# A change to a kernel

A Trainium2 kernel in raw Bass. Each change is traced through the code before it is run; then its result is given, and at the end why.

## The inputs

From the reference program:

~~~python
D_MODEL = 1024
BATCH = 1
SEQ = 256
DEPTH = 2
CTX_LEN = 256
GRID_W = 64
HEAD_DIM = 64
ROPE_THETA = 10000.0
EPS = 1e-6
NEG_INF = -1e30
D_FF = 2816
N_BRANCH = 4
BRANCH_W = 256
WA_Q_HEADS = 4
WA_KV_HEADS = 2
WA_WINDOW = 128
WA_BLOCK = 128
NA_HEADS = 4
NA_ROWS = 8
NA_COLS = 16
NA_QCOLS = 16
NA_KCOLS = 32
GA_Q_HEADS = 4
GA_KV_HEADS = 2
GA_BLOCK = 128
SSM_HEADS = 4
SSM_HEAD_DIM = 64
SSM_GROUPS = 2
SSM_STATE = 128
SSM_CONV = 5
SSM_CHUNK = 128
SSM_INNER = SSM_HEADS * SSM_HEAD_DIM
SSM_CONV_CH = SSM_INNER + 2 * SSM_GROUPS * SSM_STATE
IN_SIZES = (WA_Q_HEADS * HEAD_DIM, WA_KV_HEADS * HEAD_DIM, WA_KV_HEADS * HEAD_DIM,
            NA_HEADS * HEAD_DIM, NA_HEADS * HEAD_DIM, NA_HEADS * HEAD_DIM,
            GA_Q_HEADS * HEAD_DIM, GA_KV_HEADS * HEAD_DIM, GA_KV_HEADS * HEAD_DIM,
            SSM_INNER, SSM_CONV_CH, 2 * SSM_HEADS,
            N_BRANCH * D_MODEL)
kernel_name = 'hybrid_flow_backbone'
~~~

The reference program's inputs, by name, type and shape:

~~~text
x: float32 [1, 256, 1024]
c: float32 [1, 1024]
ctx: float32 [1, 256, 1024]
c_ctx: float32 [1024]
w_mod: float32 [2, 1024, 9216]
b_mod: float32 [2, 9216]
norm_ffn1: float32 [2, 1024]
ffn1_w_gate: float32 [2, 1024, 2816]
ffn1_w_up: float32 [2, 1024, 2816]
ffn1_w_down: float32 [2, 2816, 1024]
norm_mix: float32 [2, 1024]
w_in: float32 [2, 1024, 6920]
b_gate: float32 [2, 4096]
attn_sink: float32 [2, 4]
na_rpb: float32 [2, 4, 15, 31]
qk_norm_q: float32 [2, 64]
qk_norm_k: float32 [2, 64]
ssm_conv_w: float32 [2, 5, 768]
ssm_conv_b: float32 [2, 768]
ssm_dt_bias: float32 [2, 2, 4]
ssm_a_log: float32 [2, 2, 4]
ssm_d: float32 [2, 4]
ssm_norm: float32 [2, 256]
w_branch: float32 [2, 4, 256, 1024]
w_out: float32 [2, 1024, 1024]
norm_ffn2: float32 [2, 1024]
ffn2_w_gate: float32 [2, 1024, 2816]
ffn2_w_up: float32 [2, 1024, 2816]
ffn2_w_down: float32 [2, 2816, 1024]
final_norm: float32 [1024]
~~~

## The kernel

This version passes the check below. Parts that the changes do not touch are left out, as marked.

~~~python
# ... lines 1 to 4 stand in the diff
F32 = mybir.dt.float32
F32R = mybir.dt.float32r
ALU = mybir.AluOpType
ACT = mybir.ActivationFunctionType
AX_X = mybir.AxisListType.X
P = 128
LAYERS = 2
D = 1024
DC = D // P
LAT, CTX = 256, 256
TOK = LAT + CTX
# ... lines 16 to 20 left out
SCALE = HD ** -0.5
# ... lines 22 to 26 left out
MOD_CHUNKS = 9 * DC
AQ, AK, AV, BQ, BK, BV, CQ, CK, CV, Z, XS, SB_, SC_ = 0, 2, 3, 4, 6, 8, 10, 12, 13, 14, 16, 18, 20
# ... lines 29 to 93 left out
class Signal:
# ... lines 95 to 97 left out
    def done(self, ins, step=None):
        ins.then_inc(self.sem, self.by)
        self.count += self.by
        self.values[self.name, step] = self.count
    def mark(self, step):
        self.values[self.name, step] = self.count
    def wait(self, eng, step):
        eng.wait_ge(self.sem, self.values.get((self.name, step), self.by))
class Unit:
    def __init__(self, kind, rows, dmas):
        self.kind, self.rows, self.dmas = kind, rows, dmas
SLOTS = 4
SLOT_ROWS = 8
PARTS = [(0, 8), (8, 8), (16, 6)]
MOD_FIRST = 16
# ... lines 113 to 123 stand in the diff
        first[name] = len(units)
        units.extend(Unit(kind, rows, dmas) for _ in range(n))
    for l in range(LAYERS):
        if l == 0:
            stage("mod", MOD_FIRST, "mod", DC)
        for ffn in (1, 2):
            if ffn == 2:
                stage(("in", l), IN_CHUNKS, "product", DC)
                stage(("gates", l), EARLY, "product", DC)
                for d in range(DC):
                    if d + AHEAD < DC:
                        stage(("gate", l, d + AHEAD), 1, "product", DC)
                    stage(("branch", l, d), 1, "product", DC)
                stage(("out", l), DC, "product", DC)
# ... lines 138 to 145 stand in the diff
    for u, unit in enumerate(units):
        unit.slot = u % SLOTS
        count[unit.slot] += 16 * unit.dmas
        unit.loaded = count[unit.slot]
        unit.product = products
        products += unit.kind == "product"
    return units, first
def build(nc, values, x, c, ctx_tokens, c_ctx, w_mod, b_mod, norm_ffn1, ffn1_w_gate, ffn1_w_up, ffn1_w_down,
# ... lines 154 to 156 left out
    units, first = plan_units()
    product_units = [u for u, unit in enumerate(units) if unit.kind == "product"]
    ffn_weights = {1: (ffn1_w_gate, ffn1_w_up, ffn1_w_down), 2: (ffn2_w_gate, ffn2_w_up, ffn2_w_down)}
    with ExitStack() as ctx:
        def sb(name, shape, dt=F32, where=ctx):
            return where.enter_context(nc.sbuf_tensor(name, shape, dt))
        def signal(name, by=1):
            return Signal(nc, ctx, name, values, by)
        X = sb("X", [P, DC, TOK])
# ... lines 166 to 175 left out
        cact = sb("cact", [P, DC, 32])
        mod_row = sb("mod_row", [P, TOK])
        mod = sb("mod", [P, MOD_CHUNKS, 2])
# ... lines 179 to 182 left out
        spread_odd = sb("spread_odd", [P, 2, TOK])
        gstage = sb("gstage", [P, 2, TOK])
# ... lines 185 to 191 left out
        gatev = sb("gatev", [P, 3, DC, 2])
# ... lines 193 to 203 left out
        wdt_hi = sb("wdt_hi", [P, DC, 8], F32R)
        wdt_lo = sb("wdt_lo", [P, DC, 8], F32R)
# ... lines 206 to 211 stand in the diff
                K = sb("K", [P, 14, TOK], F32, mixer)
                v_tok = sb("v_tok", [P, 4, 4 * P], F32, mixer)
# ... lines 214 to 225 left out
        cum_rows = nc.dram_tensor("cum_rows", (LAYERS, 8, TOK), F32, kind="Internal").ap()
        gate_rows = nc.dram_tensor("gate_rows", (LAYERS, STORED, P, TOK), F32, kind="Internal").ap()
        mod_rows = nc.dram_tensor("mod_rows", (LAYERS, 2, 4, MOD_CHUNKS * P), F32, kind="Internal").ap()
        bank = [ctx.enter_context(nc.psum_tensor(f"bank{b}", [P, TOK], F32)) for b in range(8)]
        def const(name):
            lo, hi = CONST_COLS[name]
            return cst[:, lo:hi]
        def chunk(c):
            return Q[:, QCHUNKS.index(c)] if c in QCHUNKS else K[:, KCHUNKS.index(c)]
        loaded = [ctx.enter_context(nc.semaphore(f"loaded{s}")) for s in range(SLOTS)]
        unit_done = ctx.enter_context(nc.semaphore("unit_done"))
# ... lines 237 to 241 left out
        inner_hi_made = ctx.enter_context(nc.semaphore("inner_hi_made"))
        inner_lo_made = ctx.enter_context(nc.semaphore("inner_lo_made"))
# ... lines 244 to 249 stand in the diff
        const_loads = signal("const_loads", 16)
        cond_loads = signal("cond_loads", 16)
# ... lines 252 to 259 left out
        vectors = signal("vectors")
# ... lines 261 to 294 left out
        merged = signal("merged")
# ... lines 296 to 301 left out
        y_made = signal("y_made")
# ... lines 303 to 327 left out
        def gates_at(last_layer, t):
            per = 2 if last_layer else 1
# ... lines 330 to 339 left out
        def gate_bank(idx, n):
            at = (idx % 2) * LAT if n == LAT else 0
# ... lines 342 to 375 left out
        TURN_AT = 5
        def next_norm(l, name):
# ... lines 378 to 381 left out
            if name == (2, 2):
                return ((l + 1, 1), TOK) if l + 1 < LAYERS else (("final", 0), LAT)
            return None, 0
        n_roots = {next_norm(l, name)[0]: 3 * l + i for l in range(LAYERS) for i, name in enumerate([(1, 2), "out", (2, 2)])}
# ... lines 386 to 394 stand in the diff
                v = w[l].rearrange("(c p) n -> p c n", p=P)
                if rows is not None:
                    v = v[:, row0:row0 + rows, :]
                return v[:, :, bass.ds(col, P)]
            def load(u, i, per, *sources):
                unit = units[u]
                if u >= SLOTS or not isinstance(i, int):
                    old = units[u - SLOTS + per[0]]
                    if old.kind == "mod":
                        sp.wait_ge(unit_done, u - SLOTS + 1 + i * per[0])
                    else:
                        sp.wait_ge(lo_made, old.product - per[1] + 1 + i * per[1])
                for rows, src in sources:
                    sp.dma_start(raw[unit.slot][:, rows[0]:rows[1], :], src).then_inc(loaded[unit.slot], 16)
            def stage(u0, n, source):
                for j in range(SLOTS):
                    load(u0 + j, 0, (0, 0), *source(j))
                turns = (n - SLOTS) // SLOTS
# ... lines 413 to 420 left out
            for l in range(LAYERS):
                if l == 0:
                    stage(first["mod"], MOD_FIRST, lambda j: [((0, DC), columns(w_mod, 0, j * P))])
                for ffn in (1, 2):
                    wg, wu, wd = ffn_weights[ffn]
                    if ffn == 2:
# ... lines 427 to 432 left out
                        for d in range(DC):
                            if d + AHEAD < DC:
                                gate_load(first["gate", l, d + AHEAD], 3, d + AHEAD)
                            load(first["branch", l, d], 0, (0, 0),
                                 ((0, DC), w_branch[l].rearrange("k (c p) n -> p (k c) n", p=P)[:, :, d * P:(d + 1) * P]))
# ... lines 438 to 456 stand in the diff
                out_stored.done(sp.dma_start(out[0, t * P:(t + 1) * P, :], out_rows[:, t, :]), t)
            out_stored.wait(sp, 1)
        def split_hi(act, n, i=0, per=(0, 0)):
            if n >= len(product_units):
                return
            unit = units[product_units[n]]
            act.wait_ge(loaded[unit.slot], unit.loaded + i * (16 * unit.dmas * per[0] // SLOTS))
            if n >= 2:
                act.wait_ge(hi_used, n - 1 + i * per[1])
                act.wait_ge(lo_made, n - 1 + i * per[1])
            act.activation(w_hi[n % 2][:, 0:unit.rows, :], raw[unit.slot][:, 0:unit.rows, :], ACT.Copy).then_inc(hi_made, 1)
        def split_lo(dve, n, i=0, per=(0, 0)):
# ... lines 469 to 471 left out
            dve.wait_ge(hi_made, n + 1 + i * per[1])
            if n >= 2:
                dve.wait_ge(unit_done, product_units[n - 2] + 1 + i * per[0])
            dve.tensor_tensor(w_lo[n % 2][:, 0:unit.rows, :], raw[unit.slot][:, 0:unit.rows, :],
                              w_hi[n % 2][:, 0:unit.rows, :].bitcast(F32), ALU.subtract).then_inc(lo_made, 1)
        def turns(eng, n_turns, body):
            body(0)
            if n_turns > 2:
                with eng.Fori(1, n_turns - 1) as i:
# ... lines 481 to 499 stand in the diff
                unit = units[u]
                s = unit.product % 2
                pe.wait_ge(hi_made, unit.product + 1 + i * per[1])
                for psum, row0, rows, rhs, before in terms:
                    for k in range(rows):
                        if before:
                            before(k)
                        hi, lo = rhs(k)
                        pe.matmul(psum, w_hi[s][:, row0 + k, :], hi, start=(k == 0), stop=False)
                        mm = pe.matmul(psum, w_hi[s][:, row0 + k, :], lo, start=False, stop=False)
                mm.then_inc(hi_used, 1)
                pe.wait_ge(lo_made, unit.product + 1 + i * per[1])
                for psum, row0, rows, rhs, _ in terms:
                    for k in range(rows):
                        mm = pe.matmul(psum, w_lo[s][:, row0 + k, :], rhs(k)[0], start=False, stop=(k == rows - 1))
                mm.then_inc(unit_done, 1)
            def hi_pass(u, psum, n):
                unit = units[u]
                s = unit.product % 2
                pe.wait_ge(hi_made, unit.product + 1)
# ... lines 520 to 523 left out
            def lo_pass(u, psum, n):
                unit = units[u]
                s = unit.product % 2
                pe.wait_ge(lo_made, unit.product + 1)
                for k in range(DC):
                    mm = pe.matmul(psum, w_lo[s][:, k, :], h_hi[:, k, 0:n], start=False, stop=(k == DC - 1))
                mm.then_inc(unit_done, 1)
            def branch_product(l, d, n):
# ... lines 532 to 534 left out
                pe.wait_ge(hi_made, unit.product + 1)
                pe.wait_ge(lo_made, unit.product + 1)
                if d > 0 and d != 6:
                    merged.wait(pe, (l, d - 1 if d < 7 else 5))
                for k in range(4):
                    psum = branch_bank(d, k)[:, 0:n]
                    for c in range(2):
                        if d == 0:
                            y_made.wait(pe, (l, 2 * k + c))
                        row = w_hi[s][:, 2 * k + c, :]
# ... lines 545 to 552 left out
                mm.then_inc(unit_done, 1)
            def first_pair(a, b, n, key, between=None):
                for u, i, per in (a, b):
                    pe.wait_ge(lo_made, units[u].product + 1 + i * per[1])
                for step in range(DC + 2):
                    for which, ((u, _, _), k) in enumerate(((a, step), (b, step - 2))):
                        if not 0 <= k < DC:
                            continue
                        if which == 0:
                            h_made.wait(pe, (*key, k))
                        s = units[u].product % 2
                        psum, hi, lo = bank[which][:, 0:n], h_hi[:, k, 0:n], h_lo[:, k, 0:n]
                        pe.matmul(psum, w_hi[s][:, k, :], hi, start=(k == 0), stop=False)
                        mm = pe.matmul(psum, w_hi[s][:, k, :], lo, start=False, stop=False)
                        if k == DC - 1:
                            mm.then_inc(hi_used, 1)
                        mm = pe.matmul(psum, w_lo[s][:, k, :], hi, start=False, stop=(k == DC - 1))
                        if k == DC - 1:
                            mm.then_inc(unit_done, 1)
                            if which == 0 and between:
                                between()
            def h_rhs(n):
                return lambda k: (h_hi[:, k, 0:n], h_lo[:, k, 0:n])
# ... lines 576 to 581 left out
            def modulation(u, i, per, j, m):
                unit = units[u]
                pe.wait_ge(loaded[unit.slot], unit.loaded + i * (16 * per[0] // SLOTS))
                if j == 0 and m is not None:
                    pe.wait_ge(mod_copied, m)
                for k in range(DC):
                    rows = slice(32 * (k % 4), 32 * (k % 4) + 32)
                    mm = pe.matmul(bank[7][rows, j * P:(j + 1) * P], cact[:, k, :], raw[unit.slot][:, k, :],
                                   start=(k < 4), stop=(k >= 4))
                mm.then_inc(unit_done, 1)
            def turn_modulation(l, portion):
# ... lines 593 to 636 stand in the diff
                u0, a0 = first["down", l, ffn, part], add_first[l, (ffn, part)]
                rows = PARTS[part][1]
                last = inner_first[l, ffn, part] + rows
                for d in range(DC):
                    if a0 + d >= 2:
# ... lines 642 to 647 stand in the diff
                    n = in_tokens(l, NORMED[i])
                    if i > 0:
                        act_read.wait(pe, (l, "qk", i - 1))
                    squares.wait(pe, (l, "qk", i))
                    mm = pe.matmul(bank[5][:, 0:n], const("blockones"), wa[:, i % 2, 0:n], start=True, stop=True)
                elif step == "rope":
# ... lines 654 to 656 left out
                    if c in NORMED:
                        prepared.wait(pe, (l, "qk", NORMED.index(c)))
# ... lines 659 to 717 left out
            for l in range(LAYERS):
# ... lines 719 to 741 left out
                for pos, c in enumerate(IN_ORDER):
                    if pos >= 4:
                        projected.wait(pe, (l, IN_ORDER[pos - 4]))
                    if pos == 0:
                        const_loads.wait(pe, "all")
                        pe.wait_ge(inner_made, inner_first[l, 1, 2] + PARTS[2][1])
# ... lines 748 to 780 left out
                def mix(job):
                    br, i, st, _ = tasks[2 * job]
# ... lines 783 to 847 left out
                for d in range(DC):
                    pe.wait_ge(added, a0 + d - 1)
                    if d == 0:
                        merged.wait(pe, (l, 6))
                    product(u0 + d, 0, (0, 0), (bank[4 + d % 2][:, 0:n], 0, DC, h_rhs(n),
                                                (lambda k: h_made.wait(pe, (l, "merged", k))) if d == 0 else None))
# ... lines 854 to 866 left out
        def _(act):
# ... lines 868 to 871 left out
            def root(key, psum_signal, step, psum, dst, scale):
                psum_signal.wait(act, step)
# ... lines 874 to 880 stand in the diff
                        cols = slice(st * LAT, (st + 1) * LAT)
                        ins = act.activation(h_hi[:, k, cols], wa[:, k % 2, cols], ACT.Identity,
                                             bias=mod[:, 3 * mod_i * DC + k, st:st + 1])
                    h_hi_made.done(ins, (l, which, k))
# ... lines 885 to 902 stand in the diff
                        if j % 2 == 1:
                            act.wait_ge(inner_made, i * 2 + (c + 1))
                            act.activation(inner_hi[:, bass.ds(i * 2 + j // 2, 1), 0:n], wb[:, (j // 2) % 2:(j // 2) % 2 + 1, 0:n],
                                           ACT.Copy).then_inc(inner_hi_made, 1)
                turns(act, PARTS[part][1] // 2, body)
            def copy_modulation(done, m):
                act.wait_ge(unit_done, done)
                if not (isinstance(m, int) and m == 0):
                    act.wait_ge(mod_stored, m * 32)
                act.activation(mod_row[:, :], bank[7][:, :], ACT.Copy).then_inc(mod_copied, 1)
# ... lines 913 to 973 left out
            for l in range(LAYERS):
                last_layer = l == LAYERS - 1
                if l == 0:
                    for i in range(MOD_FIRST // 4):
                        copy_modulation(first["mod"] + 4 + i * 4, i)
                        if i == 1:
                            pe_start.wait(act, "packs")
# ... lines 981 to 1003 left out
                for pos, c in enumerate(IN_ORDER):
                    n = in_tokens(l, c)
                    split_hi(act, units[u0 + pos].product + 2)
                    act.wait_ge(unit_done, u0 + pos + 1)
# ... lines 1008 to 1023 left out
                def open_gate(idx, written, psum):
                    k, d = idx // DC, idx % DC
                    act.wait_ge(unit_done, written + 1)
# ... lines 1027 to 1030 left out
                    else:
# ... lines 1032 to 1035 left out
                        if d >= 4:
                            merged.wait(act, (l, d - 4))
# ... lines 1038 to 1078 left out
                def store_y(job):
                    br, i, st, _ = tasks[2 * job]
# ... lines 1081 to 1119 left out
                def split_merged(k):
                    merged.wait(act, (l, k))
                    if k == 0:
                        act.wait_ge(unit_done, first["gate", l, DC - 1] + 1)
# ... lines 1124 to 1139 left out
            for t in range(2):
                for half in range(2):
                    pe_start.wait(act, ("out", t, half))
                    ins = act.activation(out_rows[:, t, half * 512:(half + 1) * 512], bank[2 * t + half][:, :], ACT.Copy)
                    start_copied.done(ins, ("out", t))
        @block.vector
        def _(dve):
# ... lines 1147 to 1161 left out
            def norm_block(l, which, n, mod_i):
# ... lines 1163 to 1165 left out
                for k in range(DC + 1):
                    if k < DC:
# ... lines 1168 to 1170 left out
                        for st in streams(n):
                            cols = slice(st * LAT, (st + 1) * LAT)
                            ins = dve.scalar_tensor_tensor(out=wa[:, k % 2, cols], in0=X[:, k, cols], scalar=gain[:, mod_i, k, st:st + 1],
                                                           in1=rstd[:, cols], op0=ALU.mult, op1=ALU.mult)
                        normed.done(ins, (l, which, k))
                    if k >= 1:
# ... lines 1177 to 1179 left out
                        for st in streams(n):
                            cols = slice(st * LAT, (st + 1) * LAT)
                            ins = dve.scalar_tensor_tensor(out=h_lo[:, j, cols], in0=wa[:, j % 2, cols],
                                                           scalar=mod[:, 3 * mod_i * DC + j, st:st + 1],
                                                           in1=h_hi[:, j, cols].bitcast(F32), op0=ALU.add, op1=ALU.subtract)
                        h_made.done(ins, (l, which, j))
# ... lines 1186 to 1201 stand in the diff
                            dve.tensor_tensor(wb[:, b, 0:n], bank[j][:, 0:n], wa[:, b, 0:n], ALU.mult).then_inc(inner_made, 1)
                        if j % 2 == 1:
                            dve.wait_ge(inner_hi_made, i * 2 + (c + 1))
                            at_chunk = bass.ds(i * 2 + j // 2, 1)
                            dve.tensor_tensor(inner_lo[:, at_chunk, 0:n], wb[:, b:b + 1, 0:n],
                                              inner_hi[:, at_chunk, 0:n].bitcast(F32), ALU.subtract).then_inc(inner_lo_made, 1)
                turns(dve, PARTS[part][1] // 2, body)
            def add_block(l, name, u0, n, gate_i):
                norm_key, norm_n = next_norm(l, name)
                for d in range(DC):
                    split_lo(dve, units[u0 + d].product + 2)
                    if norm_key and d > 0:
                        add_square(norm_key, norm_n, d - 1)
                    for args in next_modulation(l, name, d):
                        modulation_vectors(*args)
                    dve.wait_ge(unit_done, u0 + d + 1)
                    for st in streams(n):
                        cols = slice(st * LAT, (st + 1) * LAT)
                        ins = dve.scalar_tensor_tensor(out=X[:, d, cols], in0=bank[4 + d % 2][:, cols], scalar=gatev[:, gate_i, d, st:st + 1],
# ... lines 1221 to 1240 stand in the diff
                if step in ("v", "rope", "x", "tok", "cum", "tot", "cumtok"):
                    prep_done.wait(dve, (l, step, i))
                if step == "conv":
# ... lines 1244 to 1247 left out
                    acc = wb[:, i % 2, 0:nn].rearrange("p (s t) -> p s t", t=LAT)
                    for j in range(CONV):
                        src = padded[i % 2][:, 0:nn // LAT, j:j + LAT]
                        w = vec2[:, l, V_CONVW + 6 * j + i:V_CONVW + 6 * j + i + 1]
                        if j == 0:
                            ins = dve.tensor_scalar(acc, src, w, None, ALU.mult)
                        else:
                            ins = dve.scalar_tensor_tensor(out=acc, in0=src, scalar=w, in1=acc, op0=ALU.mult, op1=ALU.add)
# ... lines 1256 to 1293 left out
                elif step == "cumtok":
                    link(dve.tensor_scalar(nct[:, :, :], bank[4][:, 0:32].rearrange("p (t r) -> p t r", t=4), -1.0, None, ALU.mult))
                    for j in range(2):
                        ins = dve.tensor_tensor(tct[:, j, :], tot[:, :], nct[:, 2 + j, :], ALU.add)
                    prepared.done(ins, (l, "cumtok", 0))
            start_loads.wait(dve, "all")
            for l in range(LAYERS):
                for g in range(2):
                    for half in range(2):
                        rows = slice(half * HD, (half + 1) * HD)
                        head = 4 * l + 2 * g + half
                        ins = dve.tensor_copy(skip_w[rows, l, g:g + 1], skip_all[rows, head:head + 1])
            link(ins)
            for l in range(LAYERS):
# ... lines 1308 to 1324 left out
                for i in range(2):
                    ins = dve.memset(padded[i][:, :, 0:2], 0.0)
                    ins = dve.memset(padded[i][:, :, 2 + LAT:4 + LAT], 0.0)
# ... lines 1328 to 1337 left out
                def bound(t):
                    br, i, st, qt = tasks[t]
                    nk = TOK if st == 0 else CTX
                    for hh in range(2):
# ... lines 1342 to 1348 left out
                        if br == 0:
                            ins = dve.tensor_scalar(smax[:, s, 1:2], smax[:, s, 0:1], sink8[:, h:h + 1], -SCALE, ALU.max, ALU.mult)
# ... lines 1351 to 1431 left out
                for d in range(DC):
# ... lines 1433 to 1436 left out
                    for k in range(4):
                        gate = (gate_slot(d, k) if k < 3 else last_gate(d))[:, 0:nq]
                        if k < 3:
                            branch_done.wait(dve, (l, d, k))
                        else:
                            dve.wait_ge(unit_done, first["branch", l, d] + 1)
# ... lines 1443 to 1445 left out
                    for k in range(1, 4):
                        merging.wait(dve, (l, d, k))
                        ins = dve.tensor_tensor(Q[:, d, 0:nq], Q[:, d, 0:nq], (gate_slot(d, k) if k < 3 else last_gate(d))[:, 0:nq], ALU.add)
# ... lines 1449 to 1466 left out
        def _(pool):
# ... lines 1468 to 1470 left out
            cleared.done(pool.memset(cact[:, :, :], 0.0), "all")
            def store_modulation(l, chunk0, m):
# ... lines 1473 to 1487 stand in the diff
                layer_loads.done(pool.dma_start(sink8[:, :], attn_sink[l:l + 1, :].to_broadcast([P, 4])))
                layer_loads.done(pool.dma_start(dtv[:, 0:1], ssm_dt_bias[l].rearrange("a (b o) -> (a b) o", o=1)))
                layer_loads.done(pool.dma_start(dtv[:, 1:2], ssm_a_log[l].rearrange("a (b o) -> (a b) o", o=1)))
                layer_loads.done(pool.dma_start(wdt_raw[:, :, :], w_in[l].rearrange("(c p) n -> p c n", p=P)[:, :, DT_COL:GATE_COL]), l)
            def neighbourhood_bias(l):
                const_loads.wait(pool, "all")
                if l == 0:
                    rows_written.wait(pool, "all")
                else:
                    merged.wait(pool, (l - 1, 7))
                for h in range(4):
                    for qr in range(ROWS):
                        t, a = qr // 2, qr % 2
                        src = bass.AP(bias_rows.tensor, bias_rows[l, h, ROWS - 1 - qr, 0, NA_COLS - 1:NA_COLS].offset,
                                      [[P - 1, GRID_W], [GRID_W * P, ROWS], [1, GRID_W]])
                        bias_loads.done(pool.dma_start(
                            nbias[a * GRID_W:(a + 1) * GRID_W, h, t, :].rearrange("p (r c) -> p r c", r=ROWS), src), l)
                bias_loads.wait(pool, l)
                tiles = [(h, t) for h in range(4) for t in range(2)]
                for h, t in tiles:
                    pool_chain.done(pool.tensor_tensor(nbias[:, h, t, :], nbias[:, h, t, :], const("nvalid"), ALU.mult), (l, h, t))
                for h, t in tiles:
                    pool_chain.wait(pool, (l, h, t))
                    bias_ready.done(pool.tensor_tensor(nbias[:, h, t, :], nbias[:, h, t, :], const("nneg"), ALU.add), l)
            def mixer_transfers(l):
                n = tokens(l, "q")
                tasks = attention_tasks(l == LAYERS - 1)
                for i in (1, 0):
                    prepared.wait(pool, (l, "rope", ROTATED.index(SWAPPED[i])))
# ... lines 1517 to 1522 left out
                def spread_rows(g):
                    for hh in range(2):
                        for r in range(2):
                            row = cum_rows[l, 4 * r + 2 * g + hh, 0:1]
# ... lines 1527 to 1536 left out
                for d in range(DC):
                    if d == 0:
                        bounded.wait(pool, (l, 2 * len(tasks) // 3 - 1, 1))
                    elif d == 1:
                        turned.wait(pool, (l, len(tasks) - 1, 1))
                    else:
                        merged.wait(pool, (l, d - 2))
                    for k in range(3):
                        gates_loaded[d % 2].done(pool.dma_start(gate_slot(d, k)[:, 0:n], gate_rows[l, k * DC + d, :, 0:n]), (l, d))
# ... lines 1546 to 1572 stand in the diff
        'norm_mix', 'w_in', 'b_gate', 'attn_sink', 'na_rpb', 'qk_norm_q', 'qk_norm_k', 'ssm_conv_w', 'ssm_conv_b',
        'ssm_dt_bias', 'ssm_a_log', 'ssm_d', 'ssm_norm', 'w_branch', 'w_out', 'norm_ffn2', 'ffn2_w_gate',
        'ffn2_w_up', 'ffn2_w_down', 'final_norm']
_OUTS = [((1, LAT, D), 'float32')]
def kernel(**inputs):
    import numpy as _np
# ... lines 1579 to 1584 left out
    for _ in range(2):
        nc = _bacc.Bacc("TRN2", target_bir_lowering=False, num_devices=1)
        args = [nc.dram_tensor(n, a.shape, _mybir.dt.from_np(a.dtype), kind="ExternalInput").ap() for n, a in arrays.items()]
        for i, (shape, dtype) in enumerate(_OUTS):
            args.append(nc.dram_tensor(f"out_{i}_dram", shape, _mybir.dt.from_np(_np.dtype(dtype)), kind="ExternalOutput").ap())
# ... lines 1590 to 1592 left out
~~~

## The check

Each version is built for the chip and then run in the instruction-level simulator with its race detector on. The run must end, and the outputs must be finite and agree with the reference within bounds. A version can fail by a data race, a semaphore race, a deadlock, NaN or inf, wrong values, a read of memory that it has not written, or a refusal by the build. The simulator fills memory that was never written with NaN and refuses most reads of bytes that still belong to an earlier tile.

## Change 1, to the kernel above

~~~diff
--- before.py
+++ after.py
@@ -1,4 +1,5 @@
 from contextlib import ExitStack
+import math
 import numpy as np
 import concourse.bass as bass
 from concourse import mybir
@@ -113,11 +114,17 @@
 AHEAD = 3
 STORED = 3 * DC
 EARLY = STORED + AHEAD
-MOD_AT = {(0, 1, 0): (0, 16, 1), (0, 1, 1): (0, 32, 1), (0, 1, 2): (0, 48, 2),
-          (0, 2, 0): (1, 0, 1), (0, 2, 1): (1, 16, 1), (0, 2, 2): (1, 32, 1),
-          (1, 1, 0): (1, 44, 1), (1, 1, 2): (1, 60, 1)}
-PORTIONS = {(0, "in"): (0, 2 * DC, (0,), ()), (0, "gate"): (2 * DC, 3 * DC, (), (0,)), (0, "rest"): (3 * DC, 9 * DC, (1, 2), (1, 2)),
-            (1, "in"): (0, 3 * DC, (0,), (0,)), (1, "rest"): (3 * DC, 9 * DC, (1, 2), (1, 2))}
+GROUP = 4
+MAC_GROUPS = [(0, chunk) for chunk in range(MOD_FIRST, MOD_CHUNKS, GROUP)] + [(1, chunk) for chunk in range(0, MOD_CHUNKS, GROUP)]
+MAC_PHASES = {(0, 1): range(0, 12), (0, 2): range(12, 24), (1, 1): range(24, 32)}
+MAC_PACE, MAC_START = 5.2, 1
+def group_streams(g):
+    l, chunk = MAC_GROUPS[g]
+    return range(1) if l == LAYERS - 1 and chunk >= 5 * DC else range(2)
+PORTIONS = {(0, "in"): (0, 2 * DC, (0,), ()), (0, "gate"): (2 * DC, 3 * DC, (), (0,)), (0, "rest"): (3 * DC, 8 * DC, (1, 2), (1,)),
+            (0, "last"): (8 * DC, 9 * DC, (), (2,)), (1, "in"): (0, 5 * DC, (0, 1), (0,)), (1, "rest"): (5 * DC, 9 * DC, (2,), (1, 2))}
+def portion_group(l, portion):
+    return [g for g, at in enumerate(MAC_GROUPS) if at[0] == l and at[1] < PORTIONS[l, portion][1]][-1]
 def plan_units():
     units, first = [], {}
     def stage(name, n, kind, rows, dmas=1):
@@ -138,8 +145,6 @@
             for part, (_, n) in enumerate(PARTS):
                 first["up", l, ffn, part] = len(units)
                 for _ in range(2 * n):
-                    if (l, ffn, part) in MOD_AT:
-                        units.extend(Unit("mod", DC, 1) for _ in range(MOD_AT[l, ffn, part][2]))
                     units.append(Unit("product", DC, 1))
                 stage(("down", l, ffn, part), DC, "product", n)
     count, products = [0] * SLOTS, 0
@@ -206,6 +211,7 @@
         with ExitStack() as region:
             inner_hi = sb("inner_hi", [P, 8, TOK], F32R, region)
             inner_lo = sb("inner_lo", [P, 8, TOK], F32R, region)
+            wm = [sb(f"wm{s}", [P, 2, TOK], F32, region) for s in range(3)]
         with ExitStack() as region:
             Q = sb("Q", [P, 8, TOK], F32, region)
             with ExitStack() as mixer:
@@ -244,6 +250,9 @@
         added = ctx.enter_context(nc.semaphore("added"))
         mod_copied = ctx.enter_context(nc.semaphore("mod_copied"))
         mod_stored = ctx.enter_context(nc.semaphore("mod_stored"))
+        wm_loaded = [signal(f"wm_loaded{s}", 16) for s in range(3)]
+        mac_steps = signal("mac_steps")
+        mac_summed = signal("mac_summed")
         mod_loads = signal("mod_loads", 16)
         mod_turned = signal("mod_turned")
         start_loads = signal("start_loads", 16)
@@ -386,9 +395,16 @@
         def next_modulation(l, name, d):
             if (l, name, d) == (0, (1, 0), 0):
                 return [(0, "gate")]
+            if (l, name, d) == (0, (2, 0), 0):
+                return [(0, "last")]
             if name == (1, 2) and d == TURN_AT:
                 return [(l, "rest")]
             return [(l + 1, "in")] if name == (2, 2) and d == TURN_AT and l + 1 < LAYERS else []
+        mac_acc = (gstage, spread_odd)
+        sum_after = {}
+        for (l, ffn), groups in MAC_PHASES.items():
+            for i, g in enumerate(groups):
+                sum_after.setdefault(first["up", l, ffn, 0] + math.ceil(MAC_PACE * (i + 1)) + MAC_START, []).append(g)
         @block.sync
         def _(sp):
             def columns(w, l, col, rows=None, row0=0):
@@ -438,19 +454,12 @@
                         stage(first["out", l], DC, lambda j: [((0, DC), columns(w_out, l, j * P))])
                     for part, (c0, n) in enumerate(PARTS):
                         u0 = first["up", l, ffn, part]
-                        extra = MOD_AT.get((l, ffn, part))
-                        ahead = extra[2] if extra else 0
-                        step = 1 + ahead
                         def turn_loads(i, per):
                             for j in range(4):
-                                for q in range(ahead):
-                                    load(u0 + step * j + q, i, per, ((0, DC), columns(
-                                        w_mod, extra[0], i * (4 * ahead * P) + (extra[1] + ahead * j + q) * P)))
-                                load(u0 + step * j + step - 1, i, per,
-                                     ((0, DC), columns((wg, wu)[j % 2], l, i * (2 * P) + (c0 + j // 2) * P)))
+                                load(u0 + j, i, per, ((0, DC), columns((wg, wu)[j % 2], l, i * (2 * P) + (c0 + j // 2) * P)))
                         turn_loads(0, (0, 0))
                         with sp.Fori(1, n // 2) as i:
-                            turn_loads(i, (4 * step, 4))
+                            turn_loads(i, (4, 4))
                         stage(first["down", l, ffn, part], DC, lambda j: [((0, n), columns(wd, l, j * P, n, c0))])
             for t in range(2):
                 start_copied.wait(sp, ("out", t))
@@ -481,19 +490,8 @@
                     body(i)
             if n_turns > 1:
                 body(n_turns - 1)
-        def at(u0, j, i, step=1):
-            j = step * j + step - 1
-            return (u0 + 4 * step * i + j, 0, (0, 0)) if isinstance(i, int) else (u0 + j, i, (4 * step, 4))
-        def step_of(l, ffn, part):
-            return 1 + MOD_AT[l, ffn, part][2] if (l, ffn, part) in MOD_AT else 1
-        mod_first = {"start": 0}
-        n_mod = MOD_FIRST // 4
-        for key in sorted(MOD_AT):
-            mod_first[key] = n_mod
-            n_mod += PARTS[key[2]][1] // 2 * MOD_AT[key][2]
-        mod_first["end"] = n_mod
-        portion_fours = {(0, "in"): MOD_FIRST // 4, (0, "gate"): mod_first[0, 1, 1], (0, "rest"): mod_first[0, 2, 0],
-                         (1, "in"): mod_first[1, 1, 0], (1, "rest"): mod_first["end"]}
+        def at(u0, j, i):
+            return (u0 + 4 * i + j, 0, (0, 0)) if isinstance(i, int) else (u0 + j, i, (4, 4))
         @block.tensor
         def _(pe):
             def product(u, i, per, *terms):
@@ -593,44 +591,47 @@
                 mod_loads.wait(pe, (l, portion))
                 r0, r1, _, _ = PORTIONS[l, portion]
                 n = r1 - r0
-                pe.wait_ge(mod_copied, portion_fours[l, portion])
+                pe.wait_ge(mod_copied, MOD_FIRST // 4)
                 for s in range(2):
                     for j in range(4):
                         mm = pe.matmul(bank[7][:, s * MOD_CHUNKS + r0:s * MOD_CHUNKS + r1], scores_flat[0:n, (4 * s + j) * P:(4 * s + j + 1) * P],
                                        const("ident")[0:n, 0:n], start=(j == 0), stop=(j == 3))
                 mod_turned.done(mm, (l, portion))
+            def sum_macs(u):
+                for g in sum_after.get(u, ()):
+                    l, chunk0 = MAC_GROUPS[g]
+                    if g == 0:
+                        vectors.wait(pe, (0, "in"))
+                    elif l == 0 and chunk0 == 3 * DC:
+                        vectors.wait(pe, (0, "gate"))
+                    elif (l, chunk0) == (1, 0):
+                        vectors.wait(pe, (0, "last"))
+                    elif (l, chunk0) == (1, 5 * DC):
+                        vectors.wait(pe, (1, "in"))
+                    mac_steps.wait(pe, (g, DC - 1, group_streams(g)[-1]))
+                    for s in group_streams(g):
+                        for q in range(GROUP):
+                            col = s * MOD_CHUNKS + chunk0 + q
+                            mm = pe.matmul(bank[7][:, col:col + 1], mac_acc[g % 2][:, s, q * P:(q + 1) * P], const("ones")[:, 0:1],
+                                           start=True, stop=True)
+                    mac_summed.done(mm, g)
             def up(l, ffn, part, n):
                 u0, c0 = first["up", l, ffn, part], inner_first[l, ffn, part]
-                step = step_of(l, ffn, part)
-                if (ffn, part) == (1, 0):
-                    vectors.wait(pe, (l, "in"))
-                if (l, ffn, part) == (0, 1, 1):
-                    vectors.wait(pe, (0, "gate"))
-                def body(i):
+                for i in range(PARTS[part][1] // 2):
                     start = 0
-                    if part == 0 and isinstance(i, int) and i == 0:
-                        m0 = mod_first.get((l, ffn, part))
-                        if step == 2:
-                            modulation(u0, 0, (0, 0), 0, m0)
+                    if part == 0 and i == 0:
                         for j in range(2):
                             pe.wait_ge(silu_done if j == 0 else inner_made, c0)
-                        first_pair(at(u0, 0, 0, step), at(u0, 1, 0, step), n, (l, ffn),
-                                   (lambda: modulation(u0 + 2, 0, (0, 0), 1, m0)) if step == 2 else None)
+                        first_pair(at(u0, 0, 0), at(u0, 1, 0), n, (l, ffn))
                         start = 2
                     for j in range(start, 4):
-                        u, ii, per = at(u0, j, i, step)
-                        for q in range(step - 1):
-                            index = (step - 1) * j + q
-                            modulation(u - (step - 1) + q, ii, per, index % 4, i * (step - 1) + (mod_first[l, ffn, part] + index // 4))
-                        if not (isinstance(i, int) and i == 0):
+                        if i > 0:
                             read = silu_done if j % 2 == 0 else inner_made
                             pe.wait_ge(read, i * 2 + (c0 + j // 2 - 1))
-                        product(*at(u0, j, i, step), (bank[j][:, 0:n], 0, DC, h_rhs(n), None))
-                turns(pe, PARTS[part][1] // 2, body)
+                        product(*at(u0, j, i), (bank[j][:, 0:n], 0, DC, h_rhs(n), None))
+                        sum_macs(u0 + 4 * i + j)
             def between(l, name, d):
                 key, n = next_norm(l, name)
-                for args in next_modulation(l, name, d):
-                    turn_modulation(*args)
                 if key and d == DC - 1:
                     sum_squares(key, n)
             def down(l, ffn, part, n):
@@ -642,6 +643,7 @@
                         pe.wait_ge(added, a0 + d - 1)
                     product(u0 + d, 0, (0, 0), (bank[4 + d % 2][:, 0:n], 0, rows, lambda k: (inner_hi[:, k, 0:n], inner_lo[:, k, 0:n]),
                                                 (lambda k: pe.wait_ge(inner_lo_made, last - rows + k + 1)) if d == 0 else None))
+                    sum_macs(u0 + d)
                     between(l, (ffn, part), d)
             def prepare(l, step, i):
                 if step == "qk":
@@ -874,7 +876,7 @@
                 roots.done(act.activation(dst, psum, ACT.Sqrt, bias=eps_col[0:psum.shape[0], 0:1], scale=scale), key)
             def norm_block(l, which, n, mod_i):
                 root((l, which), sums, (l, which), bank[6][:, 0:n], rstd[:, 0:n], 1.0 / D)
-                vectors.wait(act, (l, "in" if mod_i == 0 else "rest"))
+                vectors.wait(act, (l, "rest" if mod_i == 2 or (l, mod_i) == (0, 1) else "in"))
                 for k in range(DC):
                     normed.wait(act, (l, which, k))
                     for st in streams(n):
@@ -885,18 +887,14 @@
             def up(l, ffn, part, n):
                 u0, c0 = first["up", l, ffn, part], inner_first[l, ffn, part]
                 n0 = units[u0].product
-                step = step_of(l, ffn, part)
                 def body(i):
                     straight = isinstance(i, int)
                     for j in range(4):
-                        _, ii, per = at(u0, j, i, step)
+                        _, ii, per = at(u0, j, i)
                         c = c0 + j // 2
-                        if step > 1 and (step - 1) * (j + 1) % 4 == 0:
-                            copy_modulation(u0 + step * (j + 1) - 1 + i * (4 * step),
-                                            i * (step - 1) + (mod_first[l, ffn, part] + (step - 1) * (j + 1) // 4 - 1))
                         split_hi(act, n0 + j + 2 + (4 * i if straight else 0), ii, per)
                         if j % 2 == 0:
-                            act.wait_ge(unit_done, u0 + step * (j + 1) + i * (4 * step))
+                            act.wait_ge(unit_done, u0 + j + 1 + i * 4)
                             if not (straight and c + 2 * i < 2):
                                 act.wait_ge(inner_made, i * 2 + (c - 1))
                             act.activation(wa[:, (j // 2) % 2, 0:n], bank[j][:, 0:n], ACT.Silu).then_inc(silu_done, 1)
@@ -1186,16 +1184,15 @@
             def up(l, ffn, part, n):
                 u0, c0 = first["up", l, ffn, part], inner_first[l, ffn, part]
                 n0 = units[u0].product
-                step = step_of(l, ffn, part)
                 def body(i):
                     straight = isinstance(i, int)
                     for j in range(4):
-                        _, ii, per = at(u0, j, i, step)
+                        _, ii, per = at(u0, j, i)
                         c = c0 + j // 2
                         b = (j // 2) % 2
                         split_lo(dve, n0 + j + 2 + (4 * i if straight else 0), ii, per)
                         if j % 2 == 1:
-                            dve.wait_ge(unit_done, u0 + step * (j + 1) + i * (4 * step))
+                            dve.wait_ge(unit_done, u0 + j + 1 + i * 4)
                             dve.wait_ge(silu_done, i * 2 + (c + 1))
                             if not (straight and c + 2 * i < 2):
                                 dve.wait_ge(inner_lo_made, i * 2 + (c - 1))
@@ -1221,20 +1218,25 @@
                                                        in1=X[:, d, cols], op0=ALU.mult, op1=ALU.add)
                     ins.then_inc(added, 1)
             def modulation_vectors(l, portion):
-                mod_turned.wait(dve, (l, portion))
-                start_copied.wait(dve, "packs")
+                if (l, portion) == (0, "in"):
+                    mod_turned.wait(dve, (l, portion))
+                    start_copied.wait(dve, "packs")
+                else:
+                    mac_summed.wait(dve, portion_group(l, portion))
                 if (l, portion) == (1, "in"):
                     dve.wait_ge(added, add_first[l - 1, (1, 2)] + DC)
                 r0, r1, norms, gates = PORTIONS[l, portion]
-                for s in range(2):
+                halves = group_streams(portion_group(l, portion)) if portion != "in" else range(2)
+                for s in halves:
                     link(dve.tensor_tensor(mod[:, r0:r1, s], bank[7][:, s * MOD_CHUNKS + r0:s * MOD_CHUNKS + r1],
                                            vec1[:, l, V_BMOD + r0:V_BMOD + r1], ALU.add))
                 for i in norms:
-                    for s in range(2):
+                    for s in halves:
                         vectors.done(dve.scalar_tensor_tensor(out=gain[:, i, :, s], in0=mod[:, (3 * i + 1) * DC:(3 * i + 2) * DC, s], scalar=1.0,
                                                               in1=vec1[:, l, V_NORM + i * DC:V_NORM + (i + 1) * DC], op0=ALU.add, op1=ALU.mult), (l, portion))
                 for i in gates:
-                    vectors.done(dve.tensor_scalar(gatev[:, i, :, :], mod[:, (3 * i + 2) * DC:(3 * i + 3) * DC, :],
+                    n = len(halves)
+                    vectors.done(dve.tensor_scalar(gatev[:, i, :, 0:n], mod[:, (3 * i + 2) * DC:(3 * i + 3) * DC, 0:n],
                                                    0.5, None, ALU.mult), (l, portion))
                 vectors.wait(dve, (l, portion))
             def prepare(l, step, i):
@@ -1473,15 +1475,40 @@
                 pool.wait_ge(mod_copied, m + 1)
                 for s in range(2):
                     pool.dma_start(mod_rows[l, s, :, bass.ds(chunk0 * P, 4 * P)], mod_row[s::32, :]).then_inc(mod_stored, 16)
-            def load_modulation(l, portion):
-                pool.wait_ge(mod_stored, 32 * portion_fours[l, portion])
-                r0, r1, _, _ = PORTIONS[l, portion]
-                if portion != "in":
-                    mod_turned.wait(pool, (l, "gate" if (l, portion) == (0, "rest") else "in"))
-                elif l > 0:
-                    y_made.wait(pool, (l - 1, 7))
+            def load_modulation():
+                pool.wait_ge(mod_stored, 32 * (MOD_FIRST // 4))
+                r0, r1, _, _ = PORTIONS[0, "in"]
                 mod_loads.done(pool.dma_start(scores_flat[0:r1 - r0, :].rearrange("r (q c) -> r q c", c=P),
-                                              mod_rows[l].rearrange("s j (r c) -> r (s j) c", c=P)[r0:r1]), (l, portion))
+                                              mod_rows[0].rearrange("s j (r c) -> r (s j) c", c=P)[r0:r1]), (0, "in"))
+            def accumulate(l, ffn):
+                groups = MAC_PHASES[l, ffn]
+                pairs = [(g, h) for g in groups for h in range(DC // 2)]
+                if ffn == 2:
+                    merged.wait(pool, (l, 7))
+                def load(i):
+                    g, h = pairs[i]
+                    layer, chunk = MAC_GROUPS[g]
+                    wm_loaded[i % 3].done(pool.dma_start(
+                        wm[i % 3][:, :, :], w_mod[layer].rearrange("(k p) n -> p k n", p=P)[:, 2 * h:2 * h + 2, chunk * P:(chunk + GROUP) * P]), (g, h))
+                for i in range(3):
+                    load(i)
+                for i, (g, h) in enumerate(pairs):
+                    wm_loaded[i % 3].wait(pool, (g, h))
+                    if h == 0 and g >= 2:
+                        mac_summed.wait(pool, g - 2)
+                    for k in (2 * h, 2 * h + 1):
+                        for s in group_streams(g):
+                            acc, row = mac_acc[g % 2][:, s, :], wm[i % 3][:, k % 2, :]
+                            if k == 0:
+                                ins = pool.tensor_scalar(acc, row, cact[:, k, s:s + 1], None, ALU.mult)
+                            else:
+                                mac_steps.wait(pool, (g, k - 1, s))
+                                ins = pool.scalar_tensor_tensor(out=acc, in0=row, scalar=cact[:, k, s:s + 1], in1=acc, op0=ALU.mult, op1=ALU.add)
+                            mac_steps.done(ins, (g, k, s))
+                    last = (g, 2 * h + 1, group_streams(g)[-1])
+                    if i + 3 < len(pairs):
+                        mac_steps.wait(pool, last)
+                        load(i + 3)
             def small_loads(l):
                 if l > 0:
                     y_made.wait(pool, (l - 1, 7))
@@ -1546,27 +1573,18 @@
             small_loads(0)
             with pool.Fori(0, MOD_FIRST // 4) as i:
                 store_modulation(0, i * 4, i)
-            load_modulation(0, "in")
+            load_modulation()
             for l in range(LAYERS):
                 for h in range(4):
                     row = na_rpb[l, h, NA_ROWS - ROWS, 0:1]
                     src = bass.AP(row.tensor, row.offset, [[2 * NA_COLS - 1, 2 * ROWS - 1], [0, GRID_W], [1, P]])
                     rows_written.done(pool.dma_start(bias_rows[l, h], src), "all")
-            for key in sorted(MOD_AT):
-                l, chunk0, ahead = MOD_AT[key]
-                if key == (0, 1, 1):
-                    load_modulation(0, "gate")
-                if key == (0, 2, 0):
-                    load_modulation(0, "rest")
-                    neighbourhood_bias(0)
-                    mixer_transfers(0)
-                if key == (1, 1, 0):
-                    load_modulation(1, "in")
-                    small_loads(1)
-                m0 = mod_first[key]
-                with pool.Fori(0, PARTS[key[2]][1] // 2 * ahead) as i:
-                    store_modulation(l, i * 4 + chunk0, i + m0)
-            load_modulation(1, "rest")
+            accumulate(0, 1)
+            neighbourhood_bias(0)
+            mixer_transfers(0)
+            small_loads(1)
+            accumulate(0, 2)
+            accumulate(1, 1)
             neighbourhood_bias(1)
             mixer_transfers(1)
 _INS = ['x', 'c', 'ctx', 'c_ctx', 'w_mod', 'b_mod', 'norm_ffn1', 'ffn1_w_gate', 'ffn1_w_up', 'ffn1_w_down',
~~~

### Trace

1. The diff, hunk by hunk.
 - Import of `math`; `MOD_AT` replaced by `MAC_GROUPS`, `MAC_PHASES`, pacing, and new `PORTIONS`.
 - `plan_units`: no "mod" units inside the feed-forward parts.
 - `wm`: three [P,2,512] F32 buffers in the region of `inner_hi`/`inner_lo`.
 - Signals `wm_loaded[0..2]`, `mac_steps`, `mac_summed`.
 - `next_modulation`, `mac_acc = (gstage, spread_odd)`, `sum_after`.
 - Sync loads and `at` lose `step`.
 - PE: `sum_macs` writes columns of `bank[7]`; `up` is unrolled; `between` no longer turns modulation.
 - ACT and DVE: `copy_modulation` leaves `up`; `modulation_vectors` waits on `mac_summed`.
 - Pool: `accumulate` replaces the store/load path; the tail is reordered.

2. Group numbers. Layer 0 chunks 16, 20, ..., 68 are groups 0 to 13. Layer 1 chunks 0 to 68 are groups 14 to 31. The phases take 0–11, 12–23 and 24–31. One feed-forward block has 16+8, 16+8, 12+8 = 68 units. A group at position i is summed after unit offset ceil(5.2(i+1))+1: 7, 12, 17, ..., 64 for i = 11. `first_pair` covers only offsets 0 and 1, so it skips no sum, and 64 is below 68. A float rounding of 5.2·5 up to 27 moves a sum by one unit only.

3. Does each DVE portion wait on a sum that PE can reach?
 - (0,"gate"): group 1, offset 12, wanted at down part 0, d=0 (offset 16).
 - (0,"rest"): chunk 60, group 11, offset 64, which is down part 2, d=4; wanted at `TURN_AT = 5`.
 - (0,"last"): group 13, offset 12 of ffn 2, wanted at offset 16.
 - (1,"in"): chunk 36, group 23, offset 64; wanted at d=5.
 - (1,"rest"): group 31, position 7, offset 43; wanted at d=5 of part 2.
 In the other direction, group 2 at offset 17 waits for `vectors` (0,"gate"), which DVE makes at d=0. PE has finished d=1 by then, so neither waits on the other. Group 14 against (0,"last") has the same shape. No cycle appears.

4. Can DVE read `bank[7]` while PE writes it? The Trainium skill's PSUM page makes that a collision even at different columns of one bank and quadrant. Groups 0, 2, 14 and 24 each wait for the vectors of the previous portion. Group 12 has no such line, but (0,"rest") is read in ffn 1, and PE must take `h_made` from later DVE work before ffn 2. Inside a portion DVE reads only after its last group. `start=True` on each one-column product clears bits and not data, and nothing is added to these products afterwards. Closed.

5. Arithmetic and operands. `wm[p,k,n]` times `cact[:, k, s]`, summed over k, then `mac_acc` as stationary against a ones column, gives the output column for each chunk. Column s agrees with `mod_row[s::32]`, which used the same `cact` columns 0 and 1. Layer 1 chunks from 40 have only stream 0, and `halves` becomes `range(1)` for (1,"rest"). (1,"in") covers chunks 0–39: norms 0 and 1 with their shifts, and gate 0, both streams. The ACT `norm_block` waits agree: (1,1) takes "in", (0,1) and mod_i 2 take "rest". Gate 2 of layer 0 comes from "last", before the first add of ffn 2. All operands of the Pool instructions are in SBUF. The values hold.

6. Does sharing memory with the mixer collide? `inner_hi` and `inner_lo` take 16 KiB each, so `wm` lies at 32–44 KiB of its region, against `Q` at 0–16 and `K` at 16–44 KiB of the other. The last group of a phase is summed after `mac_steps.wait(pe, (g, DC - 1, ...))`, and later `unit_done` values order the mixer's writers after that. Coming back, `accumulate(0, 2)` begins with `merged.wait(pool, (l, 7))`. Other tensors in left-out lines 214–225 cannot be checked.

7. The accumulators. Group g waits for `mac_summed` of g-2 at h=0, so PE has read that buffer before k=0 rewrites it. Each later k waits for `(g, k - 1, s)`, covering the Pool read after write. Closed.

8. The three `wm` slots inside one phase. Pair i uses slot i%3. Before refilling, the loop has
 `mac_steps.wait(pool, last)` and `load(i + 3)`.
 First trip: pair 0, after its k=1 step for s=1, then load(3) into slot 0. Middle trip: pair 20, then load(23) into slot 2. This orders the DMA write after all of that pair's Pool reads. But it stands under `if i + 3 < len(pairs)`, so the final three pairs have no such wait.

9. What happens at the phase boundary? The tail calls `accumulate(0, 2)` and `accumulate(1, 1)` with nothing between. The first has 12·4 = 48 pairs; pairs 45, 46, 47 use slots 0, 1, 2. Pair 47 is group 23, h=3, k=6 and 7. The last waits before its k=7 instructions are for (23,6,0) and (23,6,1). These show that slots 0 and 1 are finished with, and row 0 of slot 2. The instructions (23,7,0) and (23,7,1) read `wm[2][:, 1, :]`, and Pool never waits for their increments here.
 The next call has `ffn == 1`, so the `merged` wait is skipped. It runs `for i in range(3): load(i)` at once, and load(2) writes all of `wm[2]`. `wm_loaded[2]` orders only the earlier fill. `mac_summed` is waited on only afterwards, and for group 24 it asks for group 22.

10. Could the Pool queue itself order them? The Trainium skill's GPSIMD page says that completion gates only what waits on the semaphore and does not hold back the next Pool instruction. The DMA's data is then written by separate DMA engines, and no wait in the code orders them after the Pool reads. In practice descriptor generation may delay the write past two 512-element reads, but that is timing and not an order. load(0) and load(1) between them carry no wait on those reads. The read of row 1 of `wm[2]` against the new load is an unordered write after read.

11. Remaining places. Sync loads: per=(4,4) with u0+j gives the old product plus 4i, consistent with four slots. `small_loads(1)` still waits for `y_made` of layer 0 and now precedes `accumulate(0, 2)`. `cact` reaches Pool through `mod_copied` and `mod_stored`. None of these fails.

12. Weighing. The dataflow, pacing and bank order hold. The one gap is the slot reuse between consecutive phases, present on every run as a missing order. The forecast is a data race on `wm[2]`; the remaining doubt is whether the detector counts a DMA issued by Pool as ordered behind Pool's own earlier reads.

Verdict before the run: it fails with a data race (chance of passing: 27 in 100).

### Result

The version was refused by the build.

~~~text
ValueError: I-22156: Engine Pool is invalid for TensorScalarPtr instruction. Must be DVE. A scalar_tensor_tensor runs only on the Vector engine (DVE), and the compiler refuses the program. Use nc.vector.scalar_tensor_tensor
  line 1608, in kernel: build(nc, values, *args)
  line 1468, in build: @block.gpsimd
  line 1582, in _: accumulate(0, 1)
  line 1506, in accumulate: ins = pool.scalar_tensor_tensor(out=acc, in0=row, scalar=cact[:, k, s:s + 1], in1=acc, op0=ALU.mult, op1=ALU.add)
~~~

## Trying a fix

The message refuses `pool.scalar_tensor_tensor` at line 1506 inside `accumulate(0, 1)`: only the Vector engine runs that fused instruction. The change put it in the `else` branch for k > 0. The k = 0 branch's `pool.tensor_scalar` was built before it without refusal. No other printed Pool line uses the fused form.

A repair can keep the accumulation on Pool as a multiply and an add, with a buffer for the product. Scaling `row` in place would spoil it for the second stream. `mod_row` is [P, TOK], and after `load_modulation` waits for all its stores nothing printed uses it, so no memory is added. With one buffer, each multiply must wait for the previous add, and each add for its multiply.

~~~diff
--- before.py
+++ after.py
@@ -1503,6 +1503,9 @@
                                 ins = pool.tensor_scalar(acc, row, cact[:, k, s:s + 1], None, ALU.mult)
                             else:
-                                mac_steps.wait(pool, (g, k - 1, s))
-                                ins = pool.scalar_tensor_tensor(out=acc, in0=row, scalar=cact[:, k, s:s + 1], in1=acc, op0=ALU.mult, op1=ALU.add)
+                                mac_steps.mark((g, k, s, "free"))
+                                mac_steps.wait(pool, (g, k, s, "free"))
+                                mac_steps.done(pool.tensor_scalar(mod_row[:, :], row, cact[:, k, s:s + 1], None, ALU.mult), (g, k, s, "scaled"))
+                                mac_steps.wait(pool, (g, k, s, "scaled"))
+                                ins = pool.tensor_tensor(acc, acc, mod_row[:, :], ALU.add)
                             mac_steps.done(ins, (g, k, s))
                     last = (g, 2 * h + 1, group_streams(g)[-1])
~~~

Both replacement instructions have forms already built on Pool. The "free" wait covers every earlier add, so both `acc` and `mod_row` are ordered. The "scaled" wait also finishes the last read of `wm[2]` before the next phase loads it, closing the race of step 9. `mac_steps` ends at 448 + 392 = 840 counts. What remains is mainly sharing of `wm`, `gstage` or `spread_odd` with left-out lines, and later compiler refusals; passing is likelier than not. Chance of passing: 66 in 100.

The patched version passed the check.

The run confirms that the build accepts the split multiply and add on Pool, and that the check finds no race in this order; the patched version was not run on a chip. The patch cures the fault and keeps the accumulation on Pool. It gives up the fused step for 392 further compute instructions and, with one `mod_row`, the overlap of the two streams' updates. That the "scaled" wait closes step 9's race was not tested alone.

## Why change 1 failed

The deciding rule comes from the message: Pool may not issue a fused scalar-tensor-tensor, wherever its operands lie. Before the change, the printed Pool compute was `memset` and `tensor_tensor`, and each printed fused line was on `dve`, so no printed line ran into the rule.

A second fault by the printed lines, which the refusal kept from running, is the missing order on `wm[2]` in steps 8 to 10. A refill has to wait, directly or through another signal, for the last reads of its slot; Pool's queue order does not supply that wait.

On a chip. The build refuses this version, so no program exists and nothing reaches a chip.

On a chip. The build refuses this version, so no program exists and nothing reaches a chip.

The trace in hindsight. Step 5 left out a check: "All operands of the Pool instructions are in SBUF. The values hold." The operands do lie there, and the same arithmetic passed in the patched version; the step assumed without a check that Pool may issue the opcode. Printed code gave a hint: the other `scalar_tensor_tensor` lines are all on `dve`. That called for a check of the engine, not yet for a verdict.

The counts of steps 2 and 3 stand on recounting (sums at offsets 7, 12, 17, 64; 68 units). By the printed lines the missing order of steps 8 to 10 was real. Step 12 was still wrong to call it "The one gap": the refused opcode was another and came first, so the verdict named the wrong failure.

To carry over. When a change puts a compute instruction on an engine that did not issue it before, check that this engine accepts that opcode, as well as where its operands lie. Do this before tracing order: `scalar_tensor_tensor` is accepted on the Vector engine only.
